# A change to a kernel

A Trainium2 kernel in raw Bass. Each change is traced through the code before it is run; then its result is given, and at the end why.

## The inputs

From the reference program:

~~~python
D_MODEL = 1024
BATCH = 1
SEQ = 256
DEPTH = 2
MEM_LEN = 256
NORM_EPS = 1e-6
SWA_Q_HEADS = 8
SWA_KV_HEADS = 2
SWA_HEAD_DIM = 64
SWA_WINDOW = 128
SWA_BLOCK = 128
ROPE_THETA = 150000.0
MOBA_HEADS = 8
MOBA_HEAD_DIM = 64
MOBA_BLOCK = 256
MOBA_TOPK = 3
MOBA_Q_CHUNK = 64
SSD_D_INNER = D_MODEL
SSD_HEAD_DIM = 64
SSD_HEADS = SSD_D_INNER // SSD_HEAD_DIM
SSD_GROUPS = 2
SSD_D_STATE = 128
SSD_CONV = 4
SSD_CHUNK = 128
DT_MIN = 0.001
DT_MAX = 0.1
X_HEADS = 4
X_HEAD_DIM = D_MODEL // X_HEADS
D_FF = 4 * D_MODEL
N_BRANCH = 3
SWA_Q_W = SWA_Q_HEADS * SWA_HEAD_DIM
SWA_KV_W = SWA_KV_HEADS * SWA_HEAD_DIM
MOBA_W = MOBA_HEADS * MOBA_HEAD_DIM
SSD_BC_W = SSD_GROUPS * SSD_D_STATE
SSD_XBC_W = SSD_D_INNER + 2 * SSD_BC_W
IN_SIZES = (SWA_Q_W, SWA_KV_W, SWA_KV_W, MOBA_W, MOBA_W, MOBA_W, SSD_D_INNER, SSD_XBC_W, SSD_HEADS)
D_IN_PROJ = sum(IN_SIZES)
kernel_name = 'hybrid_swa_moba_ssd_gated_block'
~~~

The reference program's inputs, by name, type and shape:

~~~text
x: float32 [1, 256, 1024]
mem: float32 [1, 256, 1024]
positions: int32 [1, 256]
norm_mix: float32 [2, 1024]
w_in: float32 [2, 1024, 4880]
w_gate: float32 [2, 1024, 3072]
b_gate: float32 [2, 3072]
swa_sinks: float32 [2, 8]
conv_w: float32 [2, 4, 1536]
conv_b: float32 [2, 1536]
dt_bias: float32 [2, 16]
a_log: float32 [2, 16]
d_skip: float32 [2, 16]
ssd_norm: float32 [2, 1024]
w_br_swa: float32 [2, 512, 1024]
w_br_moba: float32 [2, 512, 1024]
w_br_ssd: float32 [2, 1024, 1024]
w_mix_out: float32 [2, 1024, 1024]
norm_cross: float32 [2, 1024]
norm_mem: float32 [2, 1024]
w_cq: float32 [2, 1024, 1024]
w_ckv: float32 [2, 1024, 2048]
w_co: float32 [2, 1024, 1024]
norm_mlp: float32 [2, 1024]
w_up: float32 [2, 1024, 4096]
w_down: float32 [2, 4096, 1024]
final_norm: float32 [1024]
~~~

## The kernel

This version passes the check below. Parts that the changes do not touch are left out, as marked.

~~~python
import math
from contextlib import ExitStack
import numpy as np
import concourse.bass as bass
from concourse import mybir
F32 = mybir.dt.float32
F32R = mybir.dt.float32r
I32 = mybir.dt.int32
ALU = mybir.AluOpType
ACT = mybir.ActivationFunctionType
AX = mybir.AxisListType
P = 128
D = 1024
SEQ = 256
DEPTH = 2
KT = D // P
TT = SEQ // P
EPS = 1e-6
HD = 64
HEADS = 8
SWA_KV = 2
SSD_HEADS = 16
SSD_GROUPS = 2
ROPE_THETA = 150000.0
X_HEADS = 4
D_FF = 4 * D
FF_BLOCKS = D_FF // 512
NEG = -1.0e30
ATT_SCALE = HD ** -0.5
X_SCALE = (D // X_HEADS) ** -0.5
C_QA, C_KVA, C_QB, C_KB, C_VB, C_Z, C_XBC, C_DT = 0, 512, 768, 1280, 1792, 2304, 3328, 4864
PC_NORM = [0, 16, 8, 24]
PC_SSDN, PC_CONVW, PC_CONVB, PC_BGATE, PC_ROWS = 32, 40, 88, 100, 124
PC_DTB, PC_EXPA, PC_DSKIP, PC_SINK, PC_ALL = 124, 140, 156, 172, 180
RING = 3
def make_units():
    units = []
    def unit(kind, orient, weight, row, k_tiles, col, cols, act, index, part=0, first=True, last=True):
        units.append(dict(kind=kind, orient=orient, weight=weight, row=row, kt=k_tiles, col=col, cols=cols,
                          act=act, index=index, first=first, last=last, opens=len(units) - part))
    def stripe_b(kind, weight, col, cols, act, j, k_tiles=(4, 4)):
        for part, kt in enumerate(k_tiles):
            unit(kind, "B", weight, P * sum(k_tiles[:part]), kt, col, cols, act, j, part, part == 0,
                 part == len(k_tiles) - 1)
    def stripes_b(kind, weight, col, act, n):
        for j in range(n):
            stripe_b(kind, weight, col + 512 * j, 512, act, j)
    def stripes_a(kind, weight, col, act, n):
        for j in range(n):
            unit(kind, "A", weight, 0, 8, col + 256 * j, 256, act, j)
    def xbc(j):
        unit("xbc", "A", "w_in", 0, 8, C_XBC + 256 * j, 256, "h", j)
# ... lines 53 to 77 left out
    def up(f):
        for j in range(2):
            unit("up", "A", "w_up", 0, 8, 512 * f + 256 * j, 256, "hf", 2 * f + j)
    def down(f):
        for j in range(2):
            unit("down", "B", "w_down", 512 * f, 4, 512 * j, 512, "relu", 2 * f + j, 0,
                 f == 0, f == FF_BLOCKS - 1)
# ... lines 85 to 90 left out
UNITS = make_units()
NU = len(UNITS)
assert NU % RING == 0
def first_of(kind, index=0):
    return next(u for u, w in enumerate(UNITS) if w["kind"] == kind and w["index"] == index)
U_QA, U_KVA, U_VB = (first_of(k) for k in ("qa", "kva", "vb"))
U_XBC = [first_of("xbc", j) for j in range(6)]
U_Z = [first_of("z", j) for j in range(2)]
U_SWA = U_KVA + 2
U_GATE, U_BRA, U_BRB, U_BRC, U_MIX = (first_of(k) for k in ("gate", "branch_a", "branch_b", "branch_c", "mix"))
U_KX, U_QX, U_VX, U_CO, U_UP = (first_of(k) for k in ("kx", "qx", "vx", "co", "up"))
JOB_SLOT0 = U_SWA + 2
NJOBS = 24
SSD_JOB0, SSD_PAUSE = 16, 2
def job_slot(n):
    return JOB_SLOT0 + n + (SSD_PAUSE if n >= SSD_JOB0 else 0)
def job_at(s):
    return next((n for n in range(NJOBS) if job_slot(n) == s), -1)
SWA_T_SLOT = U_SWA + 1
DT_SLOT = U_VB + 1
ACS_SLOT, BTOK_SLOT, CB_SLOT, STATES_SLOT = U_XBC[3] + 2, U_XBC[4] + 3, U_XBC[5] + 4, U_XBC[5] + 6
XS_SLOTS = (U_Z[1] + 1, U_XBC[5] + 3)
MEM_SQUARE_SLOT, MEM_SCALE_SLOT = U_BRC + 1, U_BRC + 2
NORM_TURN_SLOT = {1: U_MIX, 2: U_QX - 2}
GROUPS = {U_QA: 2, U_CO + 2: 2, NU - 3: 3}
GROUP_ENDS = [u + n - 1 for u, n in GROUPS.items()]
GROUPED = [u + i for u, n in GROUPS.items() for i in range(n)]
CROSS_SLOT0 = U_QX + 1
def job_of(n):
    return n // 8, (n % 8) // 4, n % 4
S_HEAD = SEQ + 4
def head_of(j, i):
    return 2 * j + i
CLOSINGS = [(3, 0, 0, 0), (7, 0, 1, 0), (11, 1, 0, 0), (15, 1, 1, 0),
            (17, 2, 0, 0), (19, 2, 0, 1), (21, 2, 1, 0), (23, 2, 1, 1)]
CLOSE_SLOT = [job_slot(c[0]) + 2 for c in CLOSINGS]
ATTENTION_CLOSINGS, INNER_CLOSINGS, OUTER_CLOSINGS = (0, 1, 2, 3), (6, 7), (4, 5)
TURN_SLOT = [s + (2 if i in INNER_CLOSINGS else 1) for i, s in enumerate(CLOSE_SLOT)]
INNER_SLOTS = (ACS_SLOT, BTOK_SLOT, CB_SLOT) + XS_SLOTS + tuple(TURN_SLOT[i] for i in INNER_CLOSINGS)
assert len(set(INNER_SLOTS)) == len(INNER_SLOTS)
SB_, TB_, OB_, YB_ = 4, 5, 6, 7
def unit_banks(u, w):
    if w["kind"] == "down":
        return [("down", 2 * (w["index"] % 2) + t) for t in range(TT)]
    if w["orient"] == "B":
        return [(w["opens"], t) for t in range(TT)]
    if w["kind"] == "up":
        return [(u, m) for m in range(2)]
    return [(u, i) for i in range(w["cols"] // 256)]
def slot_banks(s):
    out = []
    if s == ACS_SLOT:
        out.append((YB_, ("acs",)))
    if s == CB_SLOT:
        out.append((YB_, ("cb",)))
    if s == BTOK_SLOT:
        out.append((YB_, ("btok",)))
    if s in XS_SLOTS:
        out += [(YB_, ("xs", XS_SLOTS.index(s), 0)), (SB_, ("xs", XS_SLOTS.index(s), 1))]
    for i in INNER_CLOSINGS:
        if s == TURN_SLOT[i]:
            out.append((YB_, ("closeT", i)))
    if s == SWA_T_SLOT:
        out += [(b, ("qkT", i)) for i, b in enumerate((SB_, TB_, OB_))]
    if 0 <= job_at(s) < SSD_JOB0:
        out += [(SB_, ("score", job_at(s), 0)), (TB_, ("score", job_at(s), 1))]
    if 0 <= job_at(s - 1) < SSD_JOB0:
        out.append((YB_, ("probsT", job_at(s - 1))))
    if job_at(s - 2) in [0, 4, 8, 12, 16, 18, 20, 22]:
        out.append((OB_, ("values", job_at(s - 2))))
    if s == STATES_SLOT:
        out += [(YB_, ("states", 0)), (SB_, ("states", 1))]
    for i, (_, branch, tile, group) in enumerate(CLOSINGS):
        if branch == 2 and tile == 1 and s == CLOSE_SLOT[i]:
            out.append((SB_, ("yoff", group)))
    for i in OUTER_CLOSINGS:
        if s == TURN_SLOT[i]:
            out.append((YB_, ("closeT", i)))
    for n in (1, 2):
        if s == NORM_TURN_SLOT[n]:
            out += [(SB_ + b, ("norm", n, b)) for b in range(4)]
# ... lines 172 to 185 left out
    def use(bank, key):
        where[key] = (bank, uses[bank])
        uses[bank] += 1
# ... lines 189 to 191 left out
        for key in unit_banks(u, w):
# ... lines 193 to 199 left out
        for bank, key in slot_banks(u):
            use(bank, key)
    return where, uses
BANK_OF, BANK_USES = make_banks()
class Signal:
    def __init__(self, sem, per_layer, credit=0):
        self.sem, self.per_layer, self.credit = sem, per_layer, credit
    def at(self, l, n):
        assert n + self.credit > 0
        return self.sem, l * self.per_layer + (n + self.credit)
class Steps:
    def __init__(self, eng, sem):
        self.eng, self.sem, self.n = eng, sem, 0
    def mark(self, ins):
        ins.then_inc(self.sem, 1)
        self.n += 1
    def settle(self):
        self.eng.wait_ge(self.sem, self.n)
    def link(self, ins):
        self.mark(ins)
        self.settle()
def trunk(nc, a, out):
    ctx = ExitStack()
    with ctx:
        top = [-(-nc.sbuf_base // 64) * 64]
        def at(name, shape, dtype, offset):
            return nc.alloc_sbuf_tensor_at(name, shape, dtype, offset=offset)
        def region(n_bytes):
            offset = top[0]
            top[0] += n_bytes
            assert top[0] <= nc.sbuf_usable_end, top[0]
            return offset
        def keep(name, shape, dtype=F32):
            size = int(np.prod(shape[1:])) * 4
            return at(name, shape, dtype, region(-(-size // 32) * 32))
# ... lines 235 to 278 left out
        s_sb = keep("s_sb", [P, 2, 2 * S_HEAD])
# ... lines 280 to 308 left out
        row_max = keep("row_max", [P, 2])
# ... lines 310 to 324 left out
        psum = ctx.enter_context(nc.psum_tensor("psum", [P, 8, 512], F32))
        def sem(name):
            return ctx.enter_context(nc.semaphore(name))
# ... lines 328 to 333 left out
        unit_done = Signal(sem("unit_done"), NU, RING)
        bank_full = [sem(f"bank_full{b}") for b in range(8)]
        bank_free = [sem(f"bank_free{b}") for b in range(8)]
        half_ready = sem("half_ready")
        hi_first = Signal(sem("hi_first"), 1)
        tile0_done = Signal(sem("tile0_done"), len(GROUPS))
        mem_scaled = Signal(sem("mem_scaled"), TT)
        sq_done = Signal(sem("sq_done"), 8)
        rstd_done = Signal(sem("rstd_done"), 5)
        htok_done = Signal(sem("htok_done"), TT)
        norm_hi = Signal(sem("norm_hi"), 16)
        roped = Signal(sem("roped"), 4)
        masked = Signal(sem("masked"), 16, 1)
        exp_done = Signal(sem("exp_done"), NJOBS)
        weighed = Signal(sem("weighed"), 8)
        values_done = Signal(sem("values_done"), NJOBS)
        rden_made, probs_scaled = Signal(sem("rden_made"), SSD_JOB0), Signal(sem("probs_scaled"), SSD_JOB0)
        conv_done = Signal(sem("conv_done"), 6)
        conv_tanh = Signal(sem("conv_tanh"), 6)
        xbc_ready = Signal(sem("xbc_ready"), 6)
        z_tanh = Signal(sem("z_tanh"), 4)
        sp_arg = Signal(sem("sp_arg"), 1)
        sp_exp = Signal(sem("sp_exp"), 1)
        adt_ready = Signal(sem("adt_ready"), 1)
        acs_turned = Signal(sem("acs_turned"), 1)
# ... lines 359 to 394 left out
        def norm_place(l, n, b):
            return 4 * n + ((0, 2, 1, 3)[b] if (l, n) == (0, 0) else b) + 1
        def bank(key):
            return psum[:, BANK_OF[key][0], :]
        def is_free(l, key):
            b, k = BANK_OF[key]
            return bank_free[b], l * BANK_USES[b] + (k + 1)
        def is_full(l, key):
            b, k = BANK_OF[key]
            return bank_full[b], l * FULLS[b] + (FULL_OF[key] + 1)
        def is_read(l, key):
            b, k = BANK_OF[key]
            return bank_free[b], l * BANK_USES[b] + (k + 2)
        def wait_lo(eng, l, u):
            if u % NU == 0:
                eng.wait_ge(*lo_first.at(l, 2))
            else:
                eng.wait_ge(*lo_ready.at(l, u))
        def x_left(eng, l, t):
            if l == 0:
                eng.wait_ge(x_loaded[t], 16)
                return
            for j in range(2):
                b, k = BANK_OF[("down", 2 * j + t)]
                assert k == BANK_USES[b] - 1
                eng.wait_ge(bank_free[b], l * BANK_USES[b] + 1)
        def wait_read(eng, l, keys):
            last = {}
            for key in keys:
                b, k = BANK_OF[key]
                if b not in last or k > BANK_OF[last[b]][1]:
                    last[b] = key
            for key in last.values():
                eng.wait_ge(*is_read(l, key))
        def free(key):
            return bank_free[BANK_OF[key][0]]
        def full(key):
            return bank_full[BANK_OF[key][0]]
        FULL_OF, FULLS = {}, [0] * 8
        for key, (b, k) in sorted(BANK_OF.items(), key=lambda kv: (kv[1][0], kv[1][1])):
            if isinstance(key[0], int) or key[0] in ("down", "values"):
                continue
            FULL_OF[key] = FULLS[b]
            FULLS[b] += 1
        weights = {n: a[n] for n in ("w_in", "w_gate", "w_br_swa", "w_br_moba", "w_br_ssd", "w_mix_out",
                                     "w_cq", "w_ckv", "w_co", "w_up", "w_down")}
        acs_rows = nc.dram_tensor("acs_rows", (DEPTH, TT, SSD_HEADS * P), F32, kind="Internal").ap()
        inv = nc.inline_tensor(
            (np.float32(ROPE_THETA) ** (-np.arange(HD // 2, dtype=np.float32) / np.float32(HD // 2)))
            .astype(np.float32)[None, :], "rope_inverse_frequencies")
        block = ctx.enter_context(nc.Block())
        def prev_user(u):
            return u - RING
        def unit_bank(u, i):
            return unit_banks(u, UNITS[u])[i]
        def wide(ap, n):
            return ap.unsqueeze(2).to_broadcast([P, ap.shape[1], n])
        @block.sync
        def _(sp):
            for l in range(DEPTH):
                for u, w in enumerate(UNITS):
# ... lines 456 to 464 left out
                    if n >= SSD_JOB0:
# ... lines 466 to 469 left out
                        else:
                            sp.wait_ge(*decays_made.at(l, n - 1 - SSD_JOB0))
                        _, t, j = job_of(n)
                        sp.dma_start(pT_sb[:, n % 2, :], acs_rows[l, t, 4 * j * P:4 * (j + 1) * P]
# ... lines 474 to 517 left out
        def _(pool):
            POOL_CONSTANTS = (1.0 / D, SSD_GROUPS / D, EPS, -0.5, X_SCALE ** -2 / D, X_SCALE ** -2 * EPS, -1.0)
            NORM_CONSTANTS = ((1.0 / D, EPS, 3), (1.0 / D, EPS, 3), (X_SCALE ** -2 / D, X_SCALE ** -2 * EPS, 3),
# ... lines 521 to 536 left out
            def select(ap, step, base, channel, op, fill):
                pool.affine_select(out=ap, in_=ap, pattern=[[step, P]], compare_op=op, fill=fill, base=base,
                                   channel_multiplier=channel).then_inc(const_made, 1)
# ... lines 540 to 544 left out
            def step(sem, value, ins):
                ins.then_inc(sem, 1)
                pool.wait_ge(sem, value)
            def norm(n, t0, t1, mean_made, made):
                mean, eps, power = NORM_CONSTANTS[n]
                ts = slice(t0, t1)
                step(*mean_made, pool.tensor_scalar(ms[:, n, ts], sq[:, n, ts], mean, eps, ALU.mult, ALU.add))
                pool.tensor_tensor(rstd[:, n, ts], ms[:, n, ts], pool_c[:, power, ts], ALU.pow).then_inc(made, 1)
            def weigh(l, n):
                _, c, q = job_of(n)
                if n == SSD_JOB0:
                    pool.wait_ge(*is_read(l, ("cb",)))
                pool.wait_ge(*exp_done.at(l, n + 1))
                i = SSD_GROUPS * c + q // 2
                s = s_sb[:, n % 2, 0:512].rearrange("p (h k) -> p h k", k=P)
                pool.tensor_tensor(s, s, cbT[:, i:i + 1, :].to_broadcast([P, 4, P]), ALU.mult)\
                    .then_inc(weighed.sem, 1)
# ... lines 562 to 588 left out
        NCONST = 16
        NPAR = 16 * 7
# ... lines 591 to 598 left out
            def hi(l, u):
                w, slot = UNITS[u], u % RING
                n = w["kt"] * w["cols"]
                act.wait_ge(*raw_loaded[slot].at(l, 16 * sum(loads[slot:u + 1:RING])))
                act.wait_ge(*unit_done.at(l, prev_user(u) + 1))
                act.activation(w_hi[:, slot, 0:n], raw[:, slot, 0:n], ACT.Copy).then_inc(hi_ready.sem, 1)
            def hi_half(l, u, part):
                cs = slice(1024 * part, 1024 * (part + 1))
                act.wait_ge(*unit_done.at(l, prev_user(u) + 1))
                if l == 0 and part == 0:
                    act.wait_ge((raw_first, raw_second)[u], 16)
                else:
                    act.wait_ge(*raw_loaded[u].at(l, 16))
                act.activation(w_hi[:, u, cs], raw[:, u, cs], ACT.Copy)\
                   .then_inc(hi_ready.sem if part else (hi_first, hi_second)[u].sem, 1)
            def square(n, t, src, done):
                waste = xdec[:, 512 * t:512 * (t + 1)] if n in (1, 3) else tmp[:, t, :]
                act.activation(waste.bitcast(mybir.dt.bfloat16), src[:, t, :], ACT.Square,
                               accum_out=sq[:, n, t:t + 1]).then_inc(done, 1)
# ... lines 618 to 638 left out
            def out_of_bank(l, key, dst, src=None):
                src = bank(key) if src is None else src
                act.activation(dst, src, ACT.Copy).then_inc(free(key), 1)
            def two(ap):
                return ap.rearrange("p (k n) -> p k n", n=SEQ)
# ... lines 644 to 692 left out
            def relu_high(l, j):
                act.wait_ge(*relu_sq.at(l, j + 1))
                act.activation(relu_hi[:, (j // 2) % 2, 2 * (j % 2):2 * (j % 2) + 2, :], two(pT_sb[:, j % 2, :]),
                               ACT.Copy).then_inc(relu_h.sem, 1)
            def merged_hi(l, j):
                act.wait_ge(*mg_ready.at(l, j + 1))
                act.activation(act_hi[:, 2 * j:2 * j + 2, :], mg_sb[:, 2 * j:2 * j + 2, :], ACT.Copy, scale=0.5)\
                   .then_inc(mg_hi.sem, 1)
            def turned_probs(l, n):
                if not 0 <= n < 16:
                    return
                n_cols = 2 * (job_of(n)[1] + 1) * P
                act.wait_ge(*is_full(l, ("probsT", n)))
                if n >= 2:
                    act.wait_ge(*values_done.at(l, n - 1))
                out_of_bank(l, ("probsT", n), pT_sb[:, n % 2, 0:n_cols], bank(("probsT", n))[:, 0:n_cols])
# ... lines 709 to 724 left out
            def scale_probs(l, n):
                if not 0 <= n < SSD_JOB0:
                    return
                keys = (job_of(n)[1] + 1) * P
                act.wait_ge(*rden_made.at(l, n + 1))
                for i in range(2):
                    s = s_sb[:, n % 2, i * S_HEAD:i * S_HEAD + keys]
                    ins = act.activation(s, s, ACT.Copy, scale=rden[:, n % 2, i:i + 1])
                ins.then_inc(probs_scaled.sem, 1)
# ... lines 734 to 751 left out
            def cross_exps(l, h):
                act.wait_ge(*xmax_ready.at(l, h + 1))
                if h >= 2:
                    act.wait_ge(*is_full(l, ("xprobsT", h - 2)))
                act.wait_ge(*xprobs.at(l, h))
                for t in range(TT):
                    ins = act.activation(s_sb[:, h % 2, t * SEQ:(t + 1) * SEQ],
                                         bank(("xscore", h))[:, t * SEQ:(t + 1) * SEQ], ACT.Exp,
                                         bias=xmax[:, t:t + 1], scale=rstd[:, 2, t:t + 1],
                                         accum_out=xden[:, t:t + 1])
                ins.then_inc(free(("xscore", h)), 1)
            def cross_out_hi(l, h):
                act.wait_ge(*is_full(l, ("xvalues", h)))
                act.activation(o_hi[:, 2 * h:2 * h + 2, :], two(bank(("xvalues", h))), ACT.Copy)\
                   .then_inc(xo_hi.sem, 1)
# ... lines 767 to 792 left out
            def sines():
                act.wait_ge(angle_ready, 1)
                act.activation(cos2[:, :, 0:32], angles[:, 0], ACT.Sin).then_inc(sines_ready, 1)
                act.activation(sin2[:, :, 32:64], angles[:, 1], ACT.Sin).then_inc(sines_ready, 1)
                act.wait_ge(cols_turned, 2)
                act.wait_ge(cols_ready, 1)
                act.activation(half[:], cols[:, :, 0:PC_ROWS], ACT.Copy, scale=0.5).then_inc(half_ready, 1)
                act.wait_ge(half_ready, 1)
                act.wait_ge(heads_loaded, 16 * 4)
# ... lines 802 to 892 left out
        def _(pe):
# ... lines 894 to 898 left out
            def rows_turn():
                pe.wait_ge(par_loaded, NPAR)
                pe.wait_ge(mix_cols, 1)
                for l in range(DEPTH):
                    pe.transpose(psum[:, 2 + l, 0:PC_ROWS], rows[0:PC_ROWS, l, :], ident[0:PC_ROWS, 0:PC_ROWS])\
                      .then_inc(rows_turned, 1)
# ... lines 905 to 1001 left out
                def products(x, w, ks, first=False, last=False):
                    for k in ks:
                        ins = pe.matmul(dst, x[:, 4 * u + k, ts], w[:, k, :], start=first and u == 0 and k == 0,
                                        stop=last and u == 1 and k == ks[-1])
                    return ins
# ... lines 1007 to 1031 left out
            def norm0_turn(l, t, halves=range(2)):
                pe.wait_ge(*htok_done.at(l, t + 1))
                for half in halves:
                    key = ("norm", 0, 2 * t + half)
                    pe.wait_ge(*is_free(l, key))
                    for i in range(4):
                        k = 4 * half + i
                        ins = pe.transpose(bank(key)[:, i * P:(i + 1) * P], h_tok[:, t, k * P:(k + 1) * P], ident[:])
                    ins.then_inc(full(key), 1)
            def norm_turn(l, n, banks=range(4)):
                src = mem_sb if n == 1 else x_sb
                for b in banks:
# ... lines 1044 to 1051 left out
                    for kk in range(2):
                        for t in range(TT):
                            k = 2 * b + kk
                            ins = pe.transpose(bank(key)[:, kk * SEQ + t * P:kk * SEQ + (t + 1) * P],
                                               src[:, t, k * P:(k + 1) * P], ident[:])
                    ins.then_inc(full(key), 1)
            def inner(l, u):
                if u == ACS_SLOT:
# ... lines 1060 to 1067 left out
                    for t in range(TT):
                        ins = pe.matmul(dst[0:SSD_HEADS, (t + 1) * P:(t + 2) * P], a_dt[:, t, :], tri[:],
                                        start=True, stop=True)
                    ins.then_inc(full(("acs",)), 1)
                if u == CB_SLOT:
                    pe.wait_ge(*xbc_ready.at(l, 6))
                    pe.wait_ge(*is_free(l, ("cb",)))
                    for c in range(TT):
                        for g in range(SSD_GROUPS):
                            i = SSD_GROUPS * c + g
                            ins = pe.matmul(bank(("cb",))[:, i * P:(i + 1) * P], xbcT[:, 8 + g, c * P:(c + 1) * P],
                                            xbcT[:, 10 + g, c * P:(c + 1) * P], start=True, stop=True)
                    ins.then_inc(full(("cb",)), 1)
                if u == BTOK_SLOT:
                    pe.wait_ge(*xbc_ready.at(l, 5))
                    pe.wait_ge(*is_free(l, ("btok",)))
                    for g in range(SSD_GROUPS):
                        ins = pe.transpose(bank(("btok",))[:, g * P:(g + 1) * P], xbcT[:, 8 + g, 0:P], ident[:])
                    ins.then_inc(full(("btok",)), 1)
                if u in XS_SLOTS:
                    g = XS_SLOTS.index(u)
                    pe.wait_ge(*xbc_ready.at(l, 4))
                    for t in range(TT):
                        key = ("xs", g, t)
                        pe.wait_ge(*is_free(l, key))
                        for k in range(4):
                            ins = pe.transpose(bank(key)[:, k * P:(k + 1) * P],
                                               xbcT[:, 4 * g + k, t * P:(t + 1) * P], ident[:])
                        ins.then_inc(full(key), 1)
                for i in INNER_CLOSINGS:
                    if u == TURN_SLOT[i]:
# ... lines 1099 to 1101 left out
            def swa_turn(l):
                pe.wait_ge(*roped.at(l, 4))
                for i in range(3):
                    key = ("qkT", i)
                    pe.wait_ge(*is_free(l, key))
                    for kk in range(2):
                        for t in range(TT):
                            k = 2 * i + kk
                            ins = pe.transpose(bank(key)[:, kk * SEQ + t * P:kk * SEQ + (t + 1) * P],
                                               qk_tok[:, t, k * P:(k + 1) * P], ident[:])
                    ins.then_inc(full(key), 1)
            def job_scores(l, n):
                branch, t, j = job_of(n)
                if n == 0:
                    wait_read(pe, l, [("qkT", i) for i in range(1, 3)])
                if n == 8:
                    wait_read(pe, l, [(first_of("qkb", i), 0) for i in range(4)] + [unit_bank(U_VB, t) for t in range(TT)])
                for i in range(2):
                    pe.wait_ge(*is_free(l, ("score", n, i)))
                qk = (qkT_a, qkT_b)[branch]
                k_tile = 4 + (j // 2 if branch == 0 else j)
                for i in range(2):
                    key = ("score", n, i)
                    half_p = slice(i * HD, (i + 1) * HD)
                    pe.matmul(bank(key)[:, 0:(t + 1) * P], qk[half_p, j, t * P:(t + 1) * P],
                              qk[half_p, k_tile, 0:(t + 1) * P], start=True, stop=True).then_inc(full(key), 1)
            def job_turn(l, n):
                branch, t, j = job_of(n)
                key = ("probsT", n)
                pe.wait_ge(*probs_scaled.at(l, n + 1))
                pe.wait_ge(*is_free(l, key))
                for i in range(2):
                    for k in range(t + 1):
                        c, c0 = (i * (t + 1) + k) * P, i * S_HEAD + k * P
                        ins = pe.transpose(bank(key)[:, c:c + P], s_sb[:, n % 2, c0:c0 + P], ident[:])
                ins.then_inc(full(key), 1)
            def job_values(l, n):
                branch, t, j = job_of(n)
                if branch < 2:
                    opens = n - j
                    pe.wait_ge(*is_read(l, ("probsT", n)))
                else:
                    opens = n - j % 2
                    pe.wait_ge(*weighed.at(l, n - 15))
                    if n == 16:
                        wait_read(pe, l, [("xs", 1, 0), ("xs", 1, 1)])
                key = ("values", opens)
                if n == opens:
                    pe.wait_ge(*is_free(l, key))
                if branch == 2:
                    for i in range(4):
                        c = (4 * (j % 2) + i) * HD
                        ins = pe.matmul(bank(key)[:, c:c + HD], s_sb[:, n % 2, i * P:(i + 1) * P],
                                        xdt[:, t, (4 * j + i) * HD:(4 * j + i + 1) * HD], start=True, stop=True)
                else:
                    for k in range(t + 1):
                        for i in range(2):
                            hs = slice(head_of(j, i) * HD, (head_of(j, i) + 1) * HD)
                            v = v_a[:, k, (j // 2) * HD:(j // 2 + 1) * HD] if branch == 0 else v_b[:, k, hs]
                            c = (i * (t + 1) + k) * P
                            ins = pe.matmul(bank(key)[i * HD:(i + 1) * HD, j * P:(j + 1) * P], v,
                                            pT_sb[:, n % 2, c:c + P], start=k == 0, stop=k == t)
                ins.then_inc(values_done.sem, 1)
            def close_turn(l, i):
                key = ("closeT", i)
                pe.wait_ge(*ssd_yn.at(l, i - 3))
                pe.wait_ge(*is_free(l, key))
                for k in range(4):
                    ins = pe.transpose(bank(key)[:, k * P:(k + 1) * P], y_tok[:, k * P:(k + 1) * P], ident[:])
                ins.then_inc(full(key), 1)
            def cross_scores(l, h):
                key = ("xscore", h)
                wait_read(pe, l, ([(U_KX + i, 0) for i in range(4)] if h == 0 else []) + [(U_QX + h, 0)])
                pe.wait_ge(*is_free(l, key))
                for t in range(TT):
                    for kk in range(2):
                        ins = pe.matmul(bank(key)[:, t * SEQ:(t + 1) * SEQ], q_xT[:, 2 * h + kk, t * P:(t + 1) * P],
                                        k_xT[:, 2 * h + kk, :], start=kk == 0, stop=kk == 1)
                ins.then_inc(full(key), 1)
            def cross_turn(l, h):
                key = ("xprobsT", h)
                pe.wait_ge(*xprobs.at(l, h + 1))
                pe.wait_ge(*is_free(l, key))
                for t in range(TT):
                    for m in range(2):
                        ins = pe.transpose(bank(key)[:, m * SEQ + t * P:m * SEQ + (t + 1) * P],
                                           s_sb[:, h % 2, t * SEQ + m * P:t * SEQ + (m + 1) * P], ident[:])
                ins.then_inc(full(key), 1)
            def cross_values(l, h):
                key = ("xvalues", h)
                for t in range(TT):
                    pe.wait_ge(*is_read(l, unit_bank(U_VX + 1 + 2 * (h // 2), t)))
                pe.wait_ge(*is_read(l, ("xprobsT", h)))
                pe.wait_ge(*is_free(l, key))
                for dd in range(2):
                    for m in range(2):
                        c = h * SEQ + dd * P
                        ins = pe.matmul(bank(key)[:, dd * SEQ:(dd + 1) * SEQ], v_x[:, m, c:c + P], pT_x[:, h, m, :],
                                        start=m == 0, stop=m == 1)
                ins.then_inc(full(key), 1)
            for l in range(DEPTH):
                for u in range(NU):
# ... lines 1204 to 1215 left out
                                norm_turn(l, 3, (0, 1))
                            for i in range(GROUPS[u]):
                                if u + i == NU - 1 and t == 1 and l + 1 < DEPTH:
                                    norm0_turn(l + 1, 0)
                                unit(l, u + i, (t,))
                    elif u not in GROUPED:
                        if (l, u) == (0, 2):
                            pe.wait_ge(cols_turned, 2)
                        unit(l, u)
                    h = u - CROSS_SLOT0
                    if u == SWA_T_SLOT:
                        swa_turn(l)
                    if 0 <= job_at(u) < SSD_JOB0:
                        job_scores(l, job_at(u))
                    if 0 <= job_at(u - 1) < SSD_JOB0:
                        job_turn(l, job_at(u - 1))
                    for i, (_, branch, c, g) in enumerate(CLOSINGS):
                        if branch == 2 and c == 1 and u == CLOSE_SLOT[i]:
                            key = ("yoff", g)
                            if g == 1:
                                pe.wait_ge(*is_read(l, ("states", 1)))
                            pe.wait_ge(*is_free(l, key))
                            pe.matmul(bank(key), xbcT[:, 10 + g, P:2 * P], states[:, g, :],
                                      start=True, stop=True).then_inc(full(key), 1)
                    if 0 <= job_at(u - 2):
                        job_values(l, job_at(u - 2))
                    if u == STATES_SLOT:
                        pe.wait_ge(*xdec_ready.at(l, 1))
                        for g in range(SSD_GROUPS):
                            key = ("states", g)
                            pe.wait_ge(*is_free(l, key))
                            pe.matmul(bank(key), b_tok[:, g, :], xdec[:, 512 * g:512 * (g + 1)],
                                      start=True, stop=True).then_inc(full(key), 1)
                    for i in OUTER_CLOSINGS:
                        if u == TURN_SLOT[i]:
                            close_turn(l, i)
                    if 0 <= h < X_HEADS:
# ... lines 1253 to 1261 left out
        def _(dve):
            steps = Steps(dve, dve_steps)
            TWO_PI = 2.0 * math.pi
            PI_PARTS = (6.28125, 0.0019350051879882812, TWO_PI - 6.28125 - 0.0019350051879882812)
            ROUND = 1.5 * 2.0 ** 23
# ... lines 1267 to 1290 left out
            def lo(l, u):
                slot, n = u % RING, UNITS[u]["kt"] * UNITS[u]["cols"]
                dve.wait_ge(*hi_ready.at(l, u + 1))
                dve.tensor_tensor(w_lo[:, slot, 0:n], raw[:, slot, 0:n], w_hi[:, slot, 0:n].bitcast(F32),
                                  ALU.subtract).then_inc(lo_ready.sem, 1)
            def two(ap):
                return ap.rearrange("p (k n) -> p k n", n=SEQ)
            def mem_scale(l):
                dve.wait_ge(*rstd_done.at(l, 3))
                for t in range(TT):
                    dve.tensor_scalar(mem_sb[:, t, :], mem_sb[:, t, :], rstd[:, 1, t:t + 1], None, ALU.mult)\
                       .then_inc(mem_scaled.sem, 1)
# ... lines 1303 to 1393 left out
            def add_to_x(key, t, j):
                xs = x_sb[:, t, 512 * j:512 * j + 512]
                dve.tensor_tensor(xs, xs, bank(key), ALU.add).then_inc(free(key), 1)
            def down_out(l, t, j):
                if (t, j) == (0, 0):
                    dve.wait_ge(*rstd_done.at(l, 5))
                    dve.wait_ge(*tile0_done.at(l, 3))
                if t == 1:
                    dve.wait_ge(*unit_done.at(l, NU - 1 + j))
                key, xs = ("down", 2 * j + t), x_sb[:, t, 512 * j:512 * j + 512]
                dve.scalar_tensor_tensor(xs, bank(key), rstd[:, 3, t:t + 1], xs, ALU.mult, ALU.add)\
                   .then_inc(free(key), 1)
            def start(l):
                def scaled(t):
                    dve.wait_ge(*rstd_done.at(l, t + 1))
                    dve.tensor_scalar(h_tok[:, t, :], x_sb[:, t, :], rstd[:, 0, t:t + 1], None, ALU.mult)\
                       .then_inc(htok_done.sem, 1)
                def lo_half(u, part):
                    cs = slice(1024 * part, 1024 * (part + 1))
                    if part:
                        dve.wait_ge(*hi_ready.at(l, u + 1))
                    else:
                        dve.wait_ge(*(hi_first, hi_second)[u].at(l, 1))
                    made = lo_first if u == 0 else (lo_second, lo_ready)[part]
                    dve.tensor_tensor(w_lo[:, u, cs], raw[:, u, cs], w_hi[:, u, cs].bitcast(F32), ALU.subtract)\
                       .then_inc(made.sem, 1)
# ... lines 1420 to 1448 left out
            def parameters():
                dve.wait_ge(rows_turned, DEPTH)
                dve.tensor_copy(cols[:, 0, KT:PC_ROWS], psum[:, 2, KT:PC_ROWS]).then_inc(cols_turned, 1)
                dve.tensor_copy(cols[:, 1, 0:PC_ROWS], psum[:, 3, 0:PC_ROWS]).then_inc(cols_turned, 1)
                sine_angles()
                dve.wait_ge(heads_loaded, 16 * 4)
                dve.tensor_scalar(cols[:, :, PC_SINK:PC_ALL], cols[:, :, PC_SINK:PC_ALL], 1.0 / ATT_SCALE, None,
                                  ALU.mult).then_inc(cols_ready, 1)
            def sine_tables():
                dve.wait_ge(cols_turned, 2)
                dve.wait_ge(cols_ready, 1)
                dve.wait_ge(const_made, NCONST)
                dve.wait_ge(sines_ready, 2)
                steps.mark(dve.tensor_copy(cos2[:, :, 32:64], cos2[:, :, 0:32]))
                steps.mark(dve.tensor_scalar(sin2[:, :, 0:32], sin2[:, :, 32:64], -1.0, None, ALU.mult))
                steps.settle()
                dve.wait_ge(half_ready, 1)
            def out_gain(t, j):
                key, cs = ("down", 2 * j + t), slice(512 * j, 512 * (j + 1))
                dve.wait_ge(gain_ready, 1)
                b, _ = BANK_OF[key]
                dve.wait_ge(bank_free[b], DEPTH * BANK_USES[b] + 1)
                dve.tensor_tensor(h_tok[:, t, cs], x_sb[:, t, cs], gain[:, cs], ALU.mult).then_inc(gained, 1)
            def out_lower(t):
                dve.wait_ge(rstd_fin, t + 1)
                dve.wait_ge(gained, 2 * t + 1)
                dve.tensor_scalar(h_tok[:, t, 0:512], h_tok[:, t, 0:512], rstd[:, 4, t:t + 1], None, ALU.mult)\
                   .then_inc(fin_ready, 1)
            def evacuate(l, u):
# ... lines 1478 to 1492 left out
                if kind == "qa":
# ... lines 1494 to 1496 left out
                    for t in range(TT):
# ... lines 1498 to 1500 left out
                        steps.settle()
                        dve.wait_ge(*is_read(l, key))
                        dve.wait_ge(*roped.at(l, t + 1))
                elif kind == "kva":
                    for t in range(TT):
# ... lines 1506 to 1509 left out
                        dve.tensor_tensor(sp[:, 2, t * SSD_HEADS:(t + 1) * SSD_HEADS],
                                          src[:, SEQ:SEQ + SSD_HEADS], cols[:, l, PC_DTB:PC_DTB + SSD_HEADS], ALU.add)\
                           .then_inc(free(key), 1)
                        steps.settle()
                        dve.wait_ge(*roped.at(l, 3 + t))
# ... lines 1515 to 1519 left out
                elif kind == "z":
                    for t in range(TT):
                        key = unit_bank(u, t)
                        dve.wait_ge(*z_tanh.at(l, 2 * j + t + 1))
                        dve.scalar_tensor_tensor(z_sb[:, t, 512 * j:512 * j + 512], tmp[:, t, :], 1.0, bank(key),
                                                 ALU.add, ALU.mult).then_inc(free(key), 1)
                elif kind in ("branch_a", "branch_b", "branch_c"):
                    for i, key in enumerate(unit_banks(u, w)):
# ... lines 1528 to 1531 left out
                        if kind == "branch_a":
                            dve.scalar_tensor_tensor(mg, g, 1.0, two(bank(key)), ALU.add, ALU.mult)\
                               .then_inc(free(key), 1)
                            continue
                        part = two(tmp[:, i, :])
                        dve.scalar_tensor_tensor(part, g, 1.0, two(bank(key)), ALU.add, ALU.mult)\
                           .then_inc(free(key), 1)
                        dve.wait_ge(*is_read(l, key))
                        steps.settle()
                        ins = dve.tensor_tensor(mg, mg, part, ALU.add)
# ... lines 1542 to 1550 left out
                elif kind == "up":
                    dve.wait_ge(*up_lo.at(l, j + 1))
                    for m in range(2):
                        key, s = (u, m), tmp[:, j % 2, m * SEQ:(m + 1) * SEQ]
                        dve.tensor_tensor(s, s, bank(key)[:, 0:SEQ], ALU.add).then_inc(free(key), 1)
                    for m in range(2):
                        dve.wait_ge(*is_read(l, (u, m)))
                    x = tmp[:, j % 2, :]
                    dve.scalar_tensor_tensor(pT_sb[:, j % 2, :], x, 0.0, x, ALU.max, ALU.mult)\
                       .then_inc(relu_sq.sem, 1)
            def merged_lo(l, j):
                dve.wait_ge(*mg_hi.at(l, j + 1))
                cs = slice(2 * j, 2 * j + 2)
                dve.scalar_tensor_tensor(act_lo[:, cs, :], mg_sb[:, cs, :], 0.5, act_hi[:, cs, :].bitcast(F32),
                                         ALU.mult, ALU.subtract).then_inc(mg_lo.sem, 1)
            def relu_low(l, j):
                dve.wait_ge(*relu_h.at(l, j + 1))
                f, m = (j // 2) % 2, slice(2 * (j % 2), 2 * (j % 2) + 2)
                dve.tensor_tensor(relu_lo[:, f, m, :], two(pT_sb[:, j % 2, :]), relu_hi[:, f, m, :].bitcast(F32),
                                  ALU.subtract).then_inc(relu_l.sem, 1)
            def job_mask(l, n):
                branch, t, j = job_of(n)
                if n < SSD_JOB0:
                    for i in range(2):
                        dve.wait_ge(*is_full(l, ("score", n, i)))
                else:
                    dve.wait_ge(*acs_spread.at(l, 16 * (n - SSD_JOB0 + 1)))
                if 2 <= n < 18:
                    dve.wait_ge(*is_full(l, ("probsT", n - 2)))
                elif n >= 18:
                    dve.wait_ge(*values_done.at(l, n - 1))
                if branch == 2:
                    if n == 16:
                        dve.wait_ge(*decay_arg.at(l, 1))
                    for i in range(4):
                        h = 4 * j + i
                        ins = dve.scalar_tensor_tensor(s_sb[:, n % 2, i * P:(i + 1) * P],
                                                       pT_sb[:, n % 2, i * P:(i + 1) * P],
                                                       acs[:, t, h:h + 1], mask_ssd[:], ALU.subtract, ALU.min)
                    ins.then_inc(decays_made.sem, 1)
                    return
                dve.wait_ge(*masked.at(l, n))
                dve.memset(mark_sb[:, 1 + n:2 + n], 0.0)
                keys = (t + 1) * P
                mask = (mask_swa, mask_moba)[branch][:, 2 * P - keys:2 * P]
                if branch == 0:
                    c = PC_SINK + head_of(j, 0)
                    sinks = s_sb[:, n % 2, :].rearrange("p (i k) -> p i k", k=S_HEAD)[:, :, keys:keys + 1]
                    steps.mark(dve.tensor_copy(sinks, cols[:, l, c:c + 2].unsqueeze(2)))
                for i in range(2):
                    c, key = i * S_HEAD, ("score", n, i)
                    dve.tensor_tensor_reduce(s_sb[:, n % 2, c:c + keys], bank(key)[:, 0:keys], mask, 1.0,
                                             -3.0e38, ALU.add, ALU.max, row_max[:, i:i + 1]).then_inc(free(key), 1)
                for i in range(2):
                    dve.wait_ge(*is_read(l, ("score", n, i)))
                if branch == 0:
                    c = PC_SINK + head_of(j, 0)
                    steps.link(dve.tensor_tensor(row_max[:], row_max[:], cols[:, l, c:c + 2], ALU.max))
                h = HEADS * t + head_of(j, 0)
                dve.tensor_scalar(neg_max[:, branch, h:h + 2], row_max[:], -ATT_SCALE, None, ALU.mult)\
                   .then_inc(masked.sem, 1)
            def recips(l, n):
                if not 0 <= n < SSD_JOB0:
                    return
                branch, t, j = job_of(n)
                h = HEADS * t + head_of(j, 0)
                dve.wait_ge(*exp_done.at(l, n + 1))
                dve.reciprocal(rden[:, n % 2, :], den[:, branch, h:h + 2]).then_inc(rden_made.sem, 1)
            def close(l, i):
                job, branch, t, g = CLOSINGS[i]
                before = xd_sb[:, g, t, :] if branch == 2 else None
                if branch == 2 and t == 1:
                    key, before = ("yoff", g), tmp[:, 1, :]
                    steps.settle()
                    dve.wait_ge(*is_full(l, key))
                    dve.tensor_tensor(before.rearrange("p (h d) -> p h d", d=HD),
                                      bank(key).rearrange("p (h d) -> p h d", d=HD),
                                      wide(decay[:, 1, 8 * g:8 * g + 8], HD), ALU.mult).then_inc(free(key), 1)
                    dve.wait_ge(*is_read(l, key))
                    steps.link(dve.tensor_tensor(before, before, xd_sb[:, g, t, :], ALU.add))
                dve.wait_ge(*values_done.at(l, job + 1))
                if i > 4:
                    dve.wait_ge(*is_full(l, ("closeT", i - 1)))
                key = ("values", job - 1)
                dve.tensor_tensor(y_tok[:], bank(key), before, ALU.add).then_inc(free(key), 1)
                dve.wait_ge(*is_read(l, key))
                dve.scalar_tensor_tensor(y_tok[:], y_tok[:], 0.5, z_sb[:, t, 512 * g:512 * (g + 1)],
                                         ALU.mult, ALU.mult).then_inc(ssd_y.sem, 1)
# ... lines 1639 to 1645 left out
            def close_lo_part(l, i):
# ... lines 1647 to 1650 left out
                if branch < 2:
                    d_hi, d_lo = ((ya_hi, ya_lo), (yb_hi, yb_lo))[branch]
                    dve.tensor_tensor(d_lo[:, :, ts], bank(key).rearrange("p (k n) -> p k n", n=P),
                                      d_hi[:, :, ts].bitcast(F32), ALU.subtract).then_inc(free(key), 1)
                    return
                for k in range(4):
                    c = PC_SSDN + 4 * g + k
                    ins = dve.scalar_tensor_tensor(yc_lo[:, 4 * g + k, ts], bank(key)[:, k * P:(k + 1) * P],
                                                   cols[:, l, c:c + 1], yc_hi[:, 4 * g + k, ts].bitcast(F32),
                                                   ALU.mult, ALU.subtract)
                ins.then_inc(free(key), 1)
            def cross_out_lo(l, h):
                dve.wait_ge(*xo_hi.at(l, h + 1))
                cs = slice(2 * h, 2 * h + 2)
                dve.tensor_tensor(o_lo[:, cs, :], two(bank(("xvalues", h))), o_hi[:, cs, :].bitcast(F32),
                                  ALU.subtract).then_inc(free(("xvalues", h)), 1)
            def sums_of_adt(l):
                key = ("acs",)
                n = SSD_HEADS
                dve.wait_ge(*is_full(l, key))
                dve.tensor_copy(acsT[:], bank(key)[0:SSD_HEADS, P:P + SEQ]).then_inc(acs_turned.sem, 1)
                steps.link(dve.tensor_copy(acs[:].rearrange("p t h -> p (t h)"), bank(key)[:, 0:2 * n]))
                dve.tensor_tensor(decay[:, 0, :], bank(key)[:, 2 * n:3 * n], acs[:, 0, :], ALU.subtract)\
                   .then_inc(free(key), 1)
                dve.tensor_copy(decay[:, 1, :], acs[:, 1, :]).then_inc(decay_arg.sem, 1)
            def xs_tokens(l, g):
# ... lines 1677 to 1764 left out
_INS = ["x", "mem", "positions", "norm_mix", "w_in", "w_gate", "b_gate", "swa_sinks", "conv_w", "conv_b", "dt_bias",
        "a_log", "d_skip", "ssd_norm", "w_br_swa", "w_br_moba", "w_br_ssd", "w_mix_out", "norm_cross", "norm_mem",
        "w_cq", "w_ckv", "w_co", "norm_mlp", "w_up", "w_down", "final_norm"]
def kernel(**inputs):
# ... lines 1769 to 1772 left out
    for name in _INS:
        arr = np.ascontiguousarray(inputs[name])
        arrays[f"in_{name}_dram"] = arr
        args[name] = nc.dram_tensor(f"in_{name}_dram", arr.shape, mybir.dt.from_np(arr.dtype),
                                    kind="ExternalInput").ap()
    out = nc.dram_tensor("out_0_dram", (1, SEQ, D), F32, kind="ExternalOutput").ap()
# ... lines 1779 to 1782 left out
~~~

## The check

Each version is built for the chip and then run in the instruction-level simulator with its race detector on. The run must end, and the outputs must be finite and agree with the reference within bounds. A version can fail by a data race, a semaphore race, a deadlock, NaN or inf, wrong values, a read of memory that it has not written, or a refusal by the build. The simulator fills memory that was never written with NaN and refuses most reads of bytes that still belong to an earlier tile.

## Change 1, to the kernel above

~~~diff
--- before.py
+++ after.py
@@ -119,6 +119,9 @@
 def job_of(n):
     return n // 8, (n % 8) // 4, n % 4
 S_HEAD = SEQ + 4
+COUPLES = range(0, SSD_JOB0, 2)
+def score_cols(n):
+    return slice((n % 2) * SEQ, (n % 2) * SEQ + (job_of(n)[1] + 1) * P)
 def head_of(j, i):
     return 2 * j + i
 CLOSINGS = [(3, 0, 0, 0), (7, 0, 1, 0), (11, 1, 0, 0), (15, 1, 1, 0),
@@ -152,11 +155,13 @@
             out.append((YB_, ("closeT", i)))
     if s == SWA_T_SLOT:
         out += [(b, ("qkT", i)) for i, b in enumerate((SB_, TB_, OB_))]
-    if 0 <= job_at(s) < SSD_JOB0:
+    if job_at(s) in COUPLES:
         out += [(SB_, ("score", job_at(s), 0)), (TB_, ("score", job_at(s), 1))]
     if 0 <= job_at(s - 1) < SSD_JOB0:
         out.append((YB_, ("probsT", job_at(s - 1))))
-    if job_at(s - 2) in [0, 4, 8, 12, 16, 18, 20, 22]:
+    if job_at(s - 3) in (0, 4, 8, 12):
+        out.append((OB_, ("values", job_at(s - 3))))
+    if job_at(s - 2) in (16, 18, 20, 22):
         out.append((OB_, ("values", job_at(s - 2))))
     if s == STATES_SLOT:
         out += [(YB_, ("states", 0)), (SB_, ("states", 1))]
@@ -343,6 +348,7 @@
         htok_done = Signal(sem("htok_done"), TT)
         norm_hi = Signal(sem("norm_hi"), 16)
         roped = Signal(sem("roped"), 4)
+        scored = [Signal(sem(f"scored{i}"), SSD_JOB0) for i in range(2)]
         masked = Signal(sem("masked"), 16, 1)
         exp_done = Signal(sem("exp_done"), NJOBS)
         weighed = Signal(sem("weighed"), 8)
@@ -432,7 +438,7 @@
             return bank_full[BANK_OF[key][0]]
         FULL_OF, FULLS = {}, [0] * 8
         for key, (b, k) in sorted(BANK_OF.items(), key=lambda kv: (kv[1][0], kv[1][1])):
-            if isinstance(key[0], int) or key[0] in ("down", "values"):
+            if isinstance(key[0], int) or key[0] in ("down", "values", "score"):
                 continue
             FULL_OF[key] = FULLS[b]
             FULLS[b] += 1
@@ -1116,15 +1122,16 @@
                     wait_read(pe, l, [("qkT", i) for i in range(1, 3)])
                 if n == 8:
                     wait_read(pe, l, [(first_of("qkb", i), 0) for i in range(4)] + [unit_bank(U_VB, t) for t in range(TT)])
-                for i in range(2):
+                for i in range(2) if n in COUPLES else ():
                     pe.wait_ge(*is_free(l, ("score", n, i)))
                 qk = (qkT_a, qkT_b)[branch]
                 k_tile = 4 + (j // 2 if branch == 0 else j)
                 for i in range(2):
-                    key = ("score", n, i)
+                    key = ("score", n - n % 2, i)
                     half_p = slice(i * HD, (i + 1) * HD)
-                    pe.matmul(bank(key)[:, 0:(t + 1) * P], qk[half_p, j, t * P:(t + 1) * P],
-                              qk[half_p, k_tile, 0:(t + 1) * P], start=True, stop=True).then_inc(full(key), 1)
+                    pe.matmul(bank(key)[:, score_cols(n)], qk[half_p, j, t * P:(t + 1) * P],
+                              qk[half_p, k_tile, 0:(t + 1) * P], start=True, stop=True)\
+                      .then_inc(scored[i].sem, 1)
             def job_turn(l, n):
                 branch, t, j = job_of(n)
                 key = ("probsT", n)
@@ -1225,8 +1232,9 @@
                     h = u - CROSS_SLOT0
                     if u == SWA_T_SLOT:
                         swa_turn(l)
-                    if 0 <= job_at(u) < SSD_JOB0:
-                        job_scores(l, job_at(u))
+                    if job_at(u) in COUPLES:
+                        for n in (job_at(u), job_at(u) + 1):
+                            job_scores(l, n)
                     if 0 <= job_at(u - 1) < SSD_JOB0:
                         job_turn(l, job_at(u - 1))
                     for i, (_, branch, c, g) in enumerate(CLOSINGS):
@@ -1237,7 +1245,10 @@
                             pe.wait_ge(*is_free(l, key))
                             pe.matmul(bank(key), xbcT[:, 10 + g, P:2 * P], states[:, g, :],
                                       start=True, stop=True).then_inc(full(key), 1)
-                    if 0 <= job_at(u - 2):
+                    if job_at(u - 3) in COUPLES:
+                        for n in (job_at(u - 3), job_at(u - 3) + 1):
+                            job_values(l, n)
+                    if job_at(u - 2) >= SSD_JOB0:
                         job_values(l, job_at(u - 2))
                     if u == STATES_SLOT:
                         pe.wait_ge(*xdec_ready.at(l, 1))
@@ -1572,7 +1583,7 @@
                 branch, t, j = job_of(n)
                 if n < SSD_JOB0:
                     for i in range(2):
-                        dve.wait_ge(*is_full(l, ("score", n, i)))
+                        dve.wait_ge(*scored[i].at(l, n + 1))
                 else:
                     dve.wait_ge(*acs_spread.at(l, 16 * (n - SSD_JOB0 + 1)))
                 if 2 <= n < 18:
@@ -1598,11 +1609,16 @@
                     sinks = s_sb[:, n % 2, :].rearrange("p (i k) -> p i k", k=S_HEAD)[:, :, keys:keys + 1]
                     steps.mark(dve.tensor_copy(sinks, cols[:, l, c:c + 2].unsqueeze(2)))
                 for i in range(2):
-                    c, key = i * S_HEAD, ("score", n, i)
-                    dve.tensor_tensor_reduce(s_sb[:, n % 2, c:c + keys], bank(key)[:, 0:keys], mask, 1.0,
-                                             -3.0e38, ALU.add, ALU.max, row_max[:, i:i + 1]).then_inc(free(key), 1)
-                for i in range(2):
-                    dve.wait_ge(*is_read(l, ("score", n, i)))
+                    c, key = i * S_HEAD, ("score", n - n % 2, i)
+                    ins = dve.tensor_tensor_reduce(s_sb[:, n % 2, c:c + keys], bank(key)[:, score_cols(n)], mask, 1.0,
+                                                   -3.0e38, ALU.add, ALU.max, row_max[:, i:i + 1])
+                    if n in COUPLES:
+                        steps.mark(ins)
+                    else:
+                        ins.then_inc(free(key), 1)
+                steps.settle()
+                for i in range(2) if n not in COUPLES else ():
+                    dve.wait_ge(*is_read(l, ("score", n - 1, i)))
                 if branch == 0:
                     c = PC_SINK + head_of(j, 0)
                     steps.link(dve.tensor_tensor(row_max[:], row_max[:], cols[:, l, c:c + 2], ALU.max))
~~~

### Trace

1. The hunks, in order.
- `COUPLES` = 0, 2, ..., 14. `score_cols(n)` places an even job at column 0 and an odd job at column 256, width (t+1)·128.
- `slot_banks`: `("score", n, i)` keys exist only for even n (banks SB_=4, TB_=5). `("values", 0/4/8/12)` on OB_=6 move from slot job+2 to job+3.
- New semaphores `scored[0]`, `scored[1]`, 16 per layer, no credit.
- `FULL_OF` skips "score" keys.
- `job_scores`: the `is_free` wait is kept for even n only; both jobs write the even job's bank; increments go to `scored[i]`.
- PE loop: jobs n and n+1 are scored in one slot; values of a couple are issued three slots after the even job; SSD values stay at job+2.
- `job_mask`: waits on `scored[i].at(l, n + 1)`.
- `job_mask`: reduces read `score_cols(n)`; even jobs mark `steps`, odd jobs free the bank; `steps.settle()` is added; `is_read` is kept for odd jobs.

2. Shapes. Jobs n and n+1 share `n // 8` and `(n % 8) // 4`, so branch and t agree within a couple. For t=0 (jobs 0, 1) the columns are 0:128 and 256:384. For t=1 (jobs 4, 5, and 14, 15) they are 0:256 and 256:512. All lie inside one 512-column fp32 bank, and the width equals `keys`, so the mask matches.

3. Does the second `start=True` damage the first job's scores? The Trainium skill, "PSUM — Partial Sum Buffer", states that the first-matmul flag clears written-bits over the bank and leaves data readable. Each score matmul is `start=True, stop=True`, so nothing accumulates, and job n's data survive.

4. Semaphore counts. Each job adds 1 to each `scored[i]`: 16 per layer, equal to `SSD_JOB0`. In layer 0, job 0 waits for 1, job 1 for 2, job 15 for 16; in layer 1, job 0 waits for 17. Only PE matmuls increment, and those complete in program order, so each value names one matmul. `bank_full[4]` and `bank_full[5]` lose both the increments and the `FULL_OF` entries. Each score key gets one `free` increment, from the odd job's reduce, which agrees with one use per couple. The counts balance.

5. What does the even job's wait cover? PE issue order for couple (0, 1) in slot J = `JOB_SLOT0`:
- wait `is_free(("score", 0, 0))` and `is_free(("score", 0, 1))`;
- M1: bank 4, columns 0:128, `scored[0]` → 1;
- M2: bank 5, columns 0:128, `scored[1]` → 1;
- M3: bank 4, columns 256:384, `scored[0]` → 2;
- M4: bank 5, columns 256:384, `scored[1]` → 2.

No wait stands between M2 and M3: `range(2) if n in COUPLES else ()` is empty for n=1, and the `wait_read` lines apply to n=0 and n=8 only.

On DVE, `job_mask(0, 0)` runs `dve.wait_ge(*scored[i].at(l, n + 1))` with value 1, which M1 and M2 meet. The wait `2 <= n < 18` does not apply. `masked.at(0, 0)` is 1 and is met by the credit. The reduces then read `bank(key)[:, 0:128]` of bank 4 and then bank 5.

6. Is the DVE read of bank 4 ordered with M3's write of bank 4? DVE has waited for value 1 only, so it is not behind M3 or M4. PE has not waited for any DVE signal from job 0, so M3 is not behind the read. Both cover all 128 partitions: the matmul output has `t * P:(t + 1) * P`, 128 columns of the stationary operand, and the reduce reads `[:, ...]`. The columns are disjoint, 0:128 against 256:384. The Trainium skill, "PSUM — Partial Sum Buffer", states that a TensorE write and a VectorE read in one bank and quadrant collide even on disjoint columns, and that the guard must be by bank. M3 and M4 issue directly behind M2, just as DVE is released. The same holds for bank 5 and M4. This is an unordered bank conflict.

7. Does another wait close it for later couples? For n=2, DVE also waits `is_full(("probsT", 0))`. `job_turn(0)` is issued in slot J+1, before the scores of jobs 2 and 3 in slot J+2, so it says nothing about M3 or M4 of that couple. For n=8 it waits on probsT 6, turned in slot J+7, ahead of slot J+8. For n=14 it waits on probsT 12, turned in slot J+13, ahead of J+14. `masked.at(l, n)` is DVE's own signal. All eight couples of both layers keep the gap. The DVE loop that calls `job_mask` is left out, so waits ahead of the call cannot be seen; the printed lines do not cover the second pair.

8. Odd jobs. Job 1 waits for 2, which covers M3 and M4. The next couple's matmuls wait `is_free`, raised by the odd job's reduces. The even job's reduces finished earlier through `steps.settle()`. Bank reuse between couples is ordered.

9. `row_max` and sinks. For even n, `steps.settle()` waits for the sink copy and both reduces before `tensor_tensor(row_max...)` or the `neg_max` multiply. For odd n, `is_read(("score", n - 1, i))` waits for both reduces. The next job's overwrite of `row_max` stands behind `masked.at(l, n)`. The same-engine hazards are closed.

10. Can the moved values deadlock? In slot J+3 PE issues `job_turn(2)`, then values 0 and 1. On ACT, `turned_probs(2)` waits `values_done.at(l, 1)`; values 0 needs `is_read(probsT 0)`, given earlier, and `job_turn(2)` needs `is_free(probsT 2)`, given by an earlier evacuation of bank 7. In slot J+4 come scores 4 and 5, then `job_turn(3)`, which needs probsT 2 evacuated, possible after values 0. `turned_probs(3)` needs values 1, done in J+3. The last couple (14, 15) is issued in J+17, where `job_at(J+15)` = 15 is below 16; job 16 sits at J+18 and its values at J+20. `values_done` still counts in job order. Closings need jobs 3, 7, 11, 15, whose values stay at J+5, J+9, J+13, J+17 as before. The ACT and DVE slot loops are left out; the printed waits form no cycle.

11. `pT_sb` reuse. `pT_sb[:, 0]` holds job 0 until values 0, and `turned_probs(2)` overwrites it only behind `values_done.at(l, n - 1)`. The values keys stay in the same order on bank 6, each behind its `is_free`. The two row-tile matmuls of a job still go to different banks. M1 and M3 use the same row half, as do M2 and M4.

12. Weighing. Counts, shapes, `row_max` and `pT_sb` hold, and no deadlock shows. The fault is step 6: the even job's reduce is released by `scored[i].at(l, n + 1)` while the odd job's matmul into the same bank is unordered with it. The missing order exists on every schedule, first at job 0 of layer 0 on bank 4. The values would be right if only bytes counted, so a pass remains possible should the detector compare addresses alone. The forecast is a data race of the PSUM bank conflict kind.

Verdict before the run: it fails with a data race (chance of passing: 17 in 100).

### Result

The version failed with a data race.

~~~text
PsumBankConflict: PSUM bank conflict (core 0): DVE READ(psum) and the earlier PE WRITE(psum) both use PSUM bank 4, partitions 0-31, and nothing orders them: the earlier instruction is PE instruction #294 and engine DVE is only synchronized with PE instructions through #293.
Prior Instruction I-2725 :  PE Matmult out=[dt.float32@psum_set+2304:[[4096, 128], [1, 128]]] in=[dt.float32@qkT_a_58_set+1024:[[1536, 64], [1, 128]], dt.float32@qkT_a_58_set+256:[[1536, 64], [1, 128]]] start_tensor_calc=True stop_tensor_calc=True tile_size=(64, 128) tile_position=(0, 0)  update:S[scored0]++1
Current Instruction I-10626 : DVE TENSOR_TENSOR_REDUCE_ADD_MAX out=[dt.float32@s_sb_85_set:[[1040, 128], [1, 128]], dt.float32@row_max_114_set:[[2, 128], [1, 1]]] in=[dt.float32@psum_set+2048:[[4096, 128], [1, 128]], dt.float32@mask_swa_97_set+128:[[256, 128], [1, 128]], -300000000000000000000000000000000000000, 1] isa_opcode=174 verify=True op_name=TENSOR_TENSOR_REDUCE_ADD_MAX rd1_en=True subdim=0 shape=CustomDveShape.TTSS imm2=0.0 row=1 perf_max=0 stateful=False 
~~~

## Trying a fix

Step 6 found this fault. PE instruction #294 is M3, job 1's write at psum_set+2304, 256 bytes past column 0's job 0 scores at +2048 if those offsets count bytes; the DVE read in bank 4 is synchronized only through #293. Each couple's first mask must wait for both jobs' matmuls.

~~~diff
--- before.py
+++ after.py
@@ -1584,5 +1584,5 @@
                 if n < SSD_JOB0:
                     for i in range(2):
-                        dve.wait_ge(*scored[i].at(l, n + 1))
+                        dve.wait_ge(*scored[i].at(l, n - n % 2 + 2))
                 else:
                     dve.wait_ge(*acs_spread.at(l, 16 * (n - SSD_JOB0 + 1)))
~~~

Jobs 0 and 1 now both wait for 2 on each semaphore, so M3 and M4 precede every reduce; jobs 14 and 15 wait for 16. The next couple still waits for the odd job's bank releases. Both score pairs are issued without a DVE wait between them, so this wait adds no visible cycle. The remaining risk is in the left-out slot loops and in bank 4's shared users. Chance of passing: 79 in 100.

The patched version passed the check.

The run confirms the single changed wait: the check passes with both jobs' matmuls ahead of the first reduce (not run on a chip). The patch cures the fault and keeps every other line of change 1. It gives up the overlap of the even job's reduces with the odd job's matmuls. The condition on the cause's "256 bytes past" does not hold: the offsets count fp32 elements, 2304 = 4·512 + 256, so 256 columns. The forecast's waits for 2 and for 16 are those of layer 0; layer 1 adds 16 to each.

## Why change 1 failed

The rule comes from the Trainium skill, "PSUM — Partial Sum Buffer": two engines in one bank and quadrant must be ordered, even on disjoint columns. Before the change each job held its banks alone: its matmuls waited on `is_free`, its reduces on `is_full`, and only the reduces' `free` increments released the banks.

On a chip, overlapping accesses would do harm: that page reports status 1004 and wrong data for the reader.

The trace in hindsight. The verdict was right. Steps 5 and 6 decided it, and both hold. The message settles step 12's doubt: the detector compares banks, not only bytes. Step 7 rested on the left-out DVE loop; the message shows no covering wait there for job 0, while the failing run reported nothing on bank 5 or the later couples. Step 10 rested on left-out slot loops; the patched version keeps the moved values and ends in the simulator. The trace named no second fault, and the passing run showed none.

To carry over. When a change packs two matmul outputs into disjoint columns of one PSUM bank, check that each VectorE or ScalarE read is ordered with every matmul into that bank and quadrant, not only the one whose columns are read: either the reader's wait covers the matmul, or TensorE waits for the read before it issues the matmul.
